# A change to a kernel

A Trainium2 kernel in raw Bass for eight cores. Each change is traced through the code before it is run; then its result is given, and at the end why.

## The inputs

From the reference program:

~~~python
D_MODEL = 2048
BATCH = 2
SEQ = 8192
DEPTH = 1
MIX_WIDTH = D_MODEL
HEAD_DIM = 128
POOL_WINDOWS = (2, 4, 8, 16)
N_POOL_GROUPS = len(POOL_WINDOWS)
POOL_WIDTH = MIX_WIDTH // 4
POOL_GROUP_DIM = POOL_WIDTH // N_POOL_GROUPS
ATTN_WIDTH = MIX_WIDTH - POOL_WIDTH
N_ATTN_HEADS = ATTN_WIDTH // HEAD_DIM
DILATION_PAIRS = ((128, 1), (512, 4), (2048, 16))
N_DIL_GROUPS = len(DILATION_PAIRS)
HEADS_PER_GROUP = N_ATTN_HEADS // N_DIL_GROUPS
BLOCK = 128
D_FF = ((8 * D_MODEL // 3 + 255) // 256) * 256
D_PLE = 256
NUM_BUCKETS = 32
MAX_EXACT = NUM_BUCKETS // 2
MAX_DISTANCE = 2048
EPS = 1e-6
NEG_INF = -1e30
IN_PROJ_WIDTH = POOL_WIDTH + 3 * ATTN_WIDTH
kernel_name = "hymba_pool_dilated_attn_swiglu_ple"
def setup_inputs(seed: int = 0) -> dict:
    key = jax.random.key(seed)
    ks = jax.random.split(key, 16)
    f32 = jnp.float32
    nrm = lambda k, shape, fan_in: jax.random.normal(k, shape, f32) * (fan_in ** -0.5)
    gain = lambda k, shape: 1.0 + 0.05 * jax.random.normal(k, shape, f32)
    return {
        "x": jax.random.normal(ks[0], (BATCH, SEQ, D_MODEL), f32),
        "p": jax.random.normal(ks[1], (DEPTH, BATCH, SEQ, D_PLE), f32),
        "rel_bias": 0.5 * jax.random.normal(ks[2], (NUM_BUCKETS, N_ATTN_HEADS), f32),
        "norm_mix_g": gain(ks[3], (DEPTH, D_MODEL)),
        "w_in": nrm(ks[4], (DEPTH, D_MODEL, IN_PROJ_WIDTH), D_MODEL),
        "pool_w": nrm(ks[5], (DEPTH, N_POOL_GROUPS, POOL_GROUP_DIM, POOL_GROUP_DIM), POOL_GROUP_DIM),
        "pool_scale": gain(ks[6], (DEPTH, POOL_WIDTH)),
        "w_out": nrm(ks[7], (DEPTH, MIX_WIDTH, D_MODEL), MIX_WIDTH),
        "norm_ffn_g": gain(ks[8], (DEPTH, D_MODEL)),
        "w_gate": nrm(ks[9], (DEPTH, D_MODEL, D_FF), D_MODEL),
        "w_up": nrm(ks[10], (DEPTH, D_MODEL, D_FF), D_MODEL),
        "w_down": nrm(ks[11], (DEPTH, D_FF, D_MODEL), D_FF),
        "norm_ple_g": gain(ks[12], (DEPTH, D_MODEL)),
        "w_ple_gate": nrm(ks[13], (DEPTH, D_MODEL, D_MODEL), D_MODEL),
        "w_ple_proj": nrm(ks[14], (DEPTH, D_PLE, D_MODEL), D_PLE),
        "final_norm_g": gain(ks[15], (D_MODEL,)),
    }
~~~

## The kernel

This version passes the check below. Parts that the changes do not touch are left out, as marked.

~~~python
import numpy as np
from contextlib import ExitStack
import concourse.bass as bass
import concourse.mybir as mybir
from concourse.bass_utils import run_bass_kernel_spmd
F32 = mybir.dt.float32
BF16 = mybir.dt.bfloat16
AF = mybir.ActivationFunctionType
ALU = mybir.AluOpType
NT = 2048
D = 2048
KC = 16
DFF = 5632
TT = 1024
EPS = 1e-6
QSCALE = float(128 ** -0.5)
NEG = -1e30
GD = (1, 4, 16)
NB = TT // 128
PARTS = ((0, 12), (12, 12), (24, 12), (36, 8))
G_FFN, G_PLE, G_FIN, G_MIX = range(4)
REGION = (1, 2, 3, 1, 0, 1, 2, 3)
RING3 = (0, 2, 3, 1)
def gate_order():
    units = [(2 * ap + e, b) for ap in range(2) for b in range(NB) for e in range(2)]
    order = []
    for n in range(len(units) + 2):
        if n < len(units):
            order.append(("pg",) + units[n])
        if n >= 2:
            order.append(("pp",) + units[n - 2])
    return order
GATES = gate_order()
class Signal:
    def __init__(self, nc, stack, name, counts):
        self.sem = stack.enter_context(nc.semaphore(name))
        self.value = 0
        self.at = counts.setdefault(name, {})
        self.counted = "end" in self.at
    def tick(self, event, by=1):
        self.value += by
        self.at[event] = self.value
        self.at["end"] = self.value
        return by
    def when(self, event="end"):
        return self.at[event] if self.counted else 1
def stream_order():
    order = [("T", 0), ("T", 1), ("V", 2, 0), ("T", 2), ("V", 2, 1), ("T", 3), ("V", 2, 2), ("V", 2, 3)]
    for j in range(4):
        order += [("K", 2, j, 0), ("T", 4 + j)]
    for c in range(1, 8):
        groups = [("K", 2, j, c) for j in range(4)]
        if c < 4:
            groups += [("V", 2, 4 * c + k) for k in range(4)]
        step = len(groups) // 4
        for n, key in enumerate(groups):
            order.append(key)
            if n % step == step - 1 and c < 7:
                order.append(("T", 4 * (c + 1) + n // step))
    order += [("V", 2, b) for b in range(16, 32)]
    return order
def head_groups(g, j):
    return [("K", g, j, c) for c in (4, 0, 1, 2, 3)] + [("Q", g, j, c) for c in range(4)]
def attention_order(g, fill, extra):
    order = []
    for k in range(36):
        order += [s for s in extra.get(k, ()) if s[0] in ("ST", "FB")]
        if 0 <= k - 2 < 32:
            order.append(("X", g, (k - 2) // 8, (k - 2) % 8))
        if 0 <= k - 4 < 32:
            order.append(("PV", g, (k - 4) // 8, (k - 4) % 8))
        if k < 32:
            order.append(("S", g, k // 8, k % 8))
        order += [s for s in extra.get(k, ()) if s[0] not in ("ST", "FB")]
        order += fill.get(k, ())
    return order
def spread(steps, slots):
    fill = {}
    for s, k in zip(steps, slots):
        fill.setdefault(k, []).append(s)
    return fill
def in_halves(steps):
    return [("H", s, part) for s in steps for part in range(2)]
def full_order():
    order = stream_order()
    order += [("Q", 2, 0, c) for c in range(4)]
    fill, extra = {}, {}
    for j in range(3):
        fill.update(spread(in_halves([("Q", 2, j + 1, c) for c in range(4)]), [8 * j + n for n in (0, 0, 1, 2, 3, 4, 5, 6)]))
    fill.update(spread(in_halves(head_groups(1, 0)), [24 + n for n in (0, 0, 1, 1, 2, 3, 3, 4, 4, 5, 6, 7, 7, 8, 9, 9, 10, 11)]))
    for j in range(4):
        extra[8 * j + 10] = [("ST", 2, j)]
    order += attention_order(2, fill, extra)
    order += [("V", 1, b) for b in range(20)]
    fill, extra = {}, {}
    for j in range(3):
        fill.update(spread(head_groups(1, j + 1), [8 * j + n for n in (0, 0, 1, 1, 2, 3, 4, 5, 6)]))
    fill.update(spread(head_groups(0, 0), (24, 25, 26, 27, 28, 31, 32, 33, 34)))
    for j in range(4):
        extra[8 * j + 10] = [("ST", 1, j)]
    order += attention_order(1, fill, extra)
    order += [("V", 0, b) for b in range(17)]
    fill, extra = {}, {}
    for j in range(3):
        fill.update(spread(head_groups(0, j + 1), [8 * j + n for n in (0, 0, 1, 1, 2, 3, 4, 5, 6)]))
    for j in range(4):
        extra.setdefault(8 * j + 10, []).append(("ST", 0, j))
        extra.setdefault(8 * j + 12, []).append(("FAC", j))
        for q in range(4):
            extra.setdefault(8 * j + 14 + q, []).append(("FB", j, q))
    pool = {
        24: [("UH",), ("U", 3, 0)], 25: [("U", 3, 1)], 26: [("U", 3, 2)], 27: [("U", 3, 3)],
        28: [("U", 2, 0), ("POST", 3, 0)], 29: [("POST", 3, 1), ("MIX", 3, 0)],
        30: [("U", 2, 1), ("POST", 3, 2), ("MIX", 3, 1)], 31: [("POST", 3, 3), ("MIX", 3, 2)],
        32: [("U", 2, 2), ("MIX", 3, 3)], 33: [("U", 2, 3)],
        34: [("U", 1, 0), ("POST", 2, 0)], 35: [("U", 1, 1), ("POST", 2, 1), ("MIX", 2, 0)],
        36: [("U", 1, 2), ("POST", 2, 2), ("MIX", 2, 1)], 37: [("U", 1, 3), ("POST", 2, 3), ("MIX", 2, 2)],
        38: [("U", 0, 0), ("MIX", 2, 3), ("POST", 1, 0)], 39: [("U", 0, 1), ("POST", 1, 1), ("MIX", 1, 0)],
        40: [("U", 0, 2), ("POST", 1, 2), ("MIX", 1, 1)], 41: [("U", 0, 3), ("POST", 1, 3), ("MIX", 1, 2)],
        42: [("MIX", 1, 3), ("POST", 0, 0), ("POST", 0, 1), ("MIX", 0, 0), ("POST", 0, 2), ("MIX", 0, 1),
             ("POST", 0, 3), ("MIX", 0, 2), ("MIX", 0, 3)],
    }
    for k in range(24, 36):
        fill.setdefault(k, []).extend(pool[k])
    order += attention_order(0, fill, extra)
    for k in range(36, 43):
        order += extra.get(k, [])
        order += pool[k]
    return order
def blocks_of(p):
    return 2 * p, 2 * p + 1
def key_tile(g, blk):
    return 2 * blk if g == 2 else blk // 4 * 5 + blk % 4 if g == 1 else blk
def value_tiles(g, blk):
    if g == 2:
        return blk, 16 + blk
    return key_tile(g, blk), key_tile(g, blk) + 1
def value_place(g, b):
    if g == 2:
        return b, b < 16, b % 16
    if g == 1:
        return (5 * b, True, b) if b < 4 else ((b - 4) // 4 * 5 + 1 + (b - 4) % 4, False, b - 4)
    return b, b == 0, b - 1
def build(counts):
    nc = bass.Bass("TRN2", target_bir_lowering=False)
    def din(name, shape):
        return nc.dram_tensor(name, shape, F32, kind="ExternalInput").ap()
    xh = din("xh", [2 * NT, D])
    pT_d = din("pT_in", [2, 128, NT])
    w_in = din("w_in", [D, 5120])
# ... lines 151 to 163 left out
    out_d = nc.dram_tensor("out", [NT, D], F32, kind="ExternalOutput").ap()
    num_d = nc.dram_tensor("num_d", [2, 4, 128, NT], F32, kind="Internal").ap()
    stat_d = nc.dram_tensor("stat_d", [3, 4, 2, 16, 128], F32, kind="Internal").ap()
    f_d = nc.dram_tensor("f_d", [4, 9, NT], BF16, kind="Internal").ap()
    mix_d = nc.dram_tensor("mix_d", [KC, 128, NT], BF16, kind="Internal").ap()
    x_halo = xh[0:NT, :].rearrange("(i r) f -> i r f", r=16)
    x_own = xh[NT:2 * NT, :].rearrange("(i r) f -> i r f", r=16)
    out_own = out_d.rearrange("(i r) f -> i r f", r=16)
    def wview(w, r0, nk, c0, ncols):
        return w[r0:r0 + nk * 128, c0:c0 + ncols].rearrange("(k p) n -> p k n", p=128)
    with ExitStack() as st:
        def sb(stack, name, shape, dt):
            return stack.enter_context(nc.sbuf_tensor(name, shape, dt))
        def signal(name):
            return Signal(nc, st, name, counts)
# ... lines 179 to 183 left out
        bank = [st.enter_context(nc.psum_tensor(f"bank{i}", [128, 512], F32)) for i in range(8)]
        wr = [None] * 4
        wr[0] = sb(st, "wr0", [128, 8192], BF16)
# ... lines 187 to 191 left out
        wr[1] = sb(st, "wr1", [128, 8192], BF16)
        with ExitStack() as sx:
            k2 = [sb(sx, f"k2_{j}", [128, 16, 2, 128], BF16) for j in range(2)]
        wr[2] = sb(st, "wr2", [128, 8192], BF16)
# ... lines 196 to 200 left out
        wr[3] = sb(st, "wr3", [128, 8192], BF16)
# ... lines 202 to 204 left out
        V = [None] * 3
# ... lines 206 to 212 left out
        with ExitStack() as sx:
            V[1] = sb(sx, "V1", [128, 20, 512], BF16)
            kb[1] = kb[3] = sb(sx, "kb1", [128, 20 * 128], BF16)
        num0 = [None] * 2
        with ExitStack() as sx:
            V[0] = sb(sx, "V0", [128, 17, 512], BF16)
# ... lines 219 to 221 left out
            low = sb(sx, "low", [128, 128], F32)
        hnT = sb(st, "hnT", [128, KC, TT], BF16)
        with ExitStack() as s2:
            with ExitStack() as sx:
# ... lines 226 to 229 left out
                t16 = sb(sx, "t16", [128, 16], F32)
            xnH = sb(s2, "xnH", [128, KC, 512], BF16)
            with ExitStack() as sx:
                x[0:2] = [sb(sx, f"x{i}", [128, D], F32) for i in range(2)]
# ... lines 234 to 237 left out
                rsx = sb(sx, "rsx", [128, 32], F32)
            mo = [None] * 2
            with ExitStack() as sx:
                mo[0] = sb(sx, "mo0", [128, NT], BF16)
# ... lines 242 to 246 left out
            P = [sb(s2, f"P{i}", [128, 512], BF16) for i in range(2)]
            PT = [sb(s2, f"PT{i}", [128, 512], BF16) for i in range(2)]
            with ExitStack() as sx:
                numq = [sb(sx, f"numq{i}", [128, 512], F32) for i in range(4)]
            num0[1] = sb(s2, "num1", [128, NT], F32)
            stat = [sb(s2, f"stat{i}", [128, 32], F32) for i in range(2)]
            stT = sb(s2, "stT", [32, 128], F32)
            uh = sb(s2, "uh", [128, 4, 16], F32)
        act = sb(st, "act", [128, 12 * TT], BF16)
        gbc = sb(st, "gbc", [128, D], F32)
        sg = [sb(st, f"sg{i}", [128, 512], F32) for i in range(3)]
        hb = [sb(st, f"hb{i}", [128, D], BF16) for i in range(2)]
        ss = sb(st, "ss", [128, 3, NB], F32)
        va = sb(st, "va", [128, 3, NB], F32)
        rs = sb(st, "rs", [128, 3, NB], F32)
        actv = act[:, :].rearrange("p (k n) -> p k n", k=12)
        pT = act[:, 8 * TT:10 * TT].rearrange("p (k n) -> p k n", k=2)
        wpp = [act[:, c0:c0 + D].rearrange("p (k n) -> p k n", k=2) for c0 in (10 * TT, 0)]
        const_sp = signal("const_sp")
        const_pool = signal("const_pool")
        const_dve = signal("const_dve")
        w_ld = [signal(f"w_ld{i}") for i in range(4)]
        x_in = [signal(f"x_in{i}") for i in range(4)]
        gmix_in = signal("gmix_in")
        mean_x = signal("mean_x")
        root_x = signal("root_x")
        hx_dve = signal("hx_dve")
        xT_act = signal("xT_act")
        xT_dve = signal("xT_dve")
        tail_pool = signal("tail_pool")
        fill = signal("fill")
        copy_act = signal("copy_act")
        copy_dve = signal("copy_dve")
        bm_in = [signal(f"bm_in{i}") for i in range(2)]
        bias_dve = signal("bias_dve")
        exp_act = signal("exp_act")
        pt_dve = signal("pt_dve")
        num_act = signal("num_act")
        num_out = [signal(f"num_out{i}") for i in range(4)]
        stat_out = signal("stat_out")
        fac_in = signal("fac_in")
# ... lines 288 to 302 left out
        wpp_in = signal("wpp_in")
        mix_in = [signal(f"mix_in{p}") for p in range(NB // 2)]
        h0_in = [signal(f"h0_in{a}") for a in range(4)]
        h_in = [signal(f"h_in{b}") for b in range(NB)]
        g_in = signal("g_in")
        p_in = signal("p_in")
        fill3 = signal("fill3")
        h_dve = signal("h_dve")
        mean_act = signal("mean_act")
        root_pool = signal("root_pool")
        gated_dve = signal("gated_dve")
        hb_dve = signal("hb_dve")
        hn_act = signal("hn_act")
        gate_act = signal("gate_act")
        prod_dve = signal("prod_dve")
        y_dve = signal("y_dve")
        o_out = [signal(f"o_out{i}") for i in range(2)]
        order = full_order()
        steps = [s[1] if s[0] == "H" else s for s in order if s[0] != "H" or s[2] == 1]
        pair_no = {s[1:]: n for n, s in enumerate(s for s in order if s[0] == "S")}
        head_no = {(g, j): (2 - g) * 4 + j for g in range(3) for j in range(4)}
        pool_no = {c: n for n, c in enumerate((3, 2, 1, 0))}
        last_pv = ("PV", 0, 3, 7)
        slot_of = {("K", 2): 0, ("V", 2): 1, ("Q", 2): 0, ("K", 1): 1, ("Q", 1): 2, ("V", 1): 0, ("K", 0): 3,
                   ("Q", 0): 0, ("V", 0): 1, ("U",): 2}
        def slab_of(s):
            return ("U",) if s[0] in ("U", "UH") else s[:2]
        def copier(s):
            if s[0] in ("Q", "U", "UH", "MIX"):
                return copy_act
            if s[0] == "ST":
                return copy_dve
            return copy_act if s[-1] % 2 == 0 else copy_dve
        last_copy = {}
        for s in steps:
            if s[0] in ("K", "Q", "V"):
                last_copy[(copier(s),) + (s[:2] if s[0] == "V" else s[:3])] = s
        def out_order(tt):
            if tt == 0:
                first = [(a, b) for a in range(2) for b in range(NB)]
            else:
                first = [(a, b) for b in range(NB) for a in range(2)]
            return first + [(a, b) for b in range(NB) for a in (2, 3)]
        slabs, groups3 = [], []
        for tt in range(NT // TT):
            slabs += [("out", tt, a) for a in range(4)]
            groups3 += [("out", tt, a, b) for a, b in out_order(tt)]
            for q, (f0, nf) in enumerate(PARTS):
                for fl in range(f0, f0 + nf):
                    if fl % 4 == 0:
# ... lines 353 to 358 left out
            groups3 += [(kind, tt, a, b) for kind, a, b in GATES]
        slab_no = {key: n for n, key in enumerate(slabs)}
        slab_last = {}
        for key in groups3:
# ... lines 363 to 368 left out
        units = [key for key in groups3 if key[0] in ("g", "pg")]
        unit_no = {key: n for n, key in enumerate(units)}
        def freed3(key):
            if key[0] in ("out", "dn"):
                return h_dve, key
            if key[0] in ("g", "pg"):
                return gate_act, key
            return (prod_dve, key) if key[0] == "u" else (gated_dve, key)
        def unit_end(unit):
            return (prod_dve, ("u",) + unit[1:]) if unit[0] == "g" else (h_dve, unit)
        place, before, reader = {}, {}, {}
        def put(key, n, sig, event):
            place[key] = n
            before[key] = reader.get(n)
            reader[n] = (sig, event)
# ... lines 384 to 408 left out
        for n, key in enumerate(groups3):
            put(key, n % 6, *freed3(key))
        def bank3(key):
            return bank[place[key]]
        def query_place(g, j, c):
            buf = qb[head_no[g, j] % 2][:, :]
            if g == 2:
                return buf.rearrange("p (r i) -> p r i", r=16)[:, :, 32 * c:32 * c + 32]
            if g == 1:
                return buf.rearrange("p (r b a i) -> p r b a i", r=4, b=4, a=4)[:, :, c, :, :]
            return buf.rearrange("p (b r i) -> p b r i", b=16, r=16)[:, 4 * c:4 * c + 4, :, :]
        def query_source(g, src):
            if g == 2:
                return src.rearrange("p (i r) -> p r i", r=16)
            if g == 1:
                return src.rearrange("p (i a r) -> p r a i", a=4, r=4)
            return src.rearrange("p (b i r) -> p b r i", b=4, r=16)
        def keys_of(g, j):
            return k2[j][:, :, :, :].rearrange("p r h i -> p (r h i)") if g == 2 else kb[head_no[g, j] - 4]
        def key_place(g, j, c):
            if g == 2:
                if c < 4:
                    return k2[j][:, 4 * c:4 * c + 4, 0, :]
                return k2[j][:, :, 1, 32 * (c - 4):32 * (c - 4) + 32]
            buf = kb[head_no[g, j] - 4]
            at = 0 if c == 4 else 1 + c
            if g == 1:
                return buf[:, :].rearrange("p (r b i) -> p r b i", r=4, b=5)[:, :, at, :]
            return buf[:, 0:128] if c == 4 else buf[:, 128 + 512 * c:640 + 512 * c]
        def key_source(g, c, src):
            if g == 2:
                return src.rearrange("p (r i) -> p r i", r=4) if c < 4 else src.rearrange("p (i r) -> p r i", r=16)
            if g == 1:
                return src.rearrange("p (i r) -> p r i", r=4)
            return src[:, 0:128] if c == 4 else src
        def sums_place(g, j, t):
            if g == 2:
                return numq[t % 4][:, :]
            if g == 1:
                return numq[t % 4][:, :].rearrange("p (a b i) -> p a b i", a=4, b=4)
            return num0[j % 2][:, :].rearrange("p (r b i) -> p r b i", r=16, i=8)[:, :, 4 * t:4 * t + 4, :]
        def sums_source(g, src):
            if g == 2:
                return src
            if g == 1:
                return src.rearrange("p (b a i) -> p a b i", a=4, b=4)
            return src.rearrange("p (b r i) -> p r b i", b=4, r=16)
        def tensor_program():
            pe = nc.tensor
            pe.wait_ge(const_pool.sem, const_pool.when("i"))
            seen = set()
            def group(key):
                if before[key]:
                    sig, event = before[key]
                    pe.wait_ge(sig.sem, sig.when(event))
                return bank[place[key]]
            def slab(s):
                key = slab_of(s)
                if key not in seen:
                    pe.wait_ge(w_ld[slot_of[key]].sem, w_ld[slot_of[key]].when(key))
                    seen.add(key)
                return wr[slot_of[key]][:, :].rearrange("p (k n) -> p k n", k=KC)
            def copied(kind, g, j=None):
                key = (kind, g) if j is None else (kind, g, j)
                for sig in (copy_act, copy_dve):
                    if (sig,) + key in last_copy:
                        pe.wait_ge(sig.sem, sig.when(last_copy[(sig,) + key]))
            def turned_x(n):
                pe.wait_ge(xT_act.sem, xT_act.when(n))
                pe.wait_ge(xT_dve.sem, xT_dve.when(n))
            for s in order:
                ks, opened = range(KC), None
                if s[0] == "H":
                    ks, opened, s = range(8 * s[2], 8 * s[2] + 8), s[2] == 1, s[1]
                if s[0] == "T":
                    n = s[1]
                    pe.wait_ge(hx_dve.sem, hx_dve.when(n))
                    for half in range(2):
                        bv = group(("T", n, half))[:, :].bitcast(BF16)
                        for k in range(8):
                            c = (8 * half + k) * 128
                            t = pe.transpose(bv[:, k * 128:(k + 1) * 128], hx[:, c:c + 128], identb[:])
                        t.then_inc(fill.sem, fill.tick(("T", n, half)))
                elif s[0] in ("K", "Q"):
                    kind, g, j, c = s
                    wv = slab(s)[:, :, j * 128:(j + 1) * 128]
                    if g == 2 and kind == "K":
                        turned_x(4 * c + 3)
                        src = xnT[:, :, REGION[c] * 512:(REGION[c] + 1) * 512]
                    elif c < 4:
                        src = xnT[:, :, c * 512:(c + 1) * 512]
                    else:
                        if s == ("K", 1, 0, 4):
                            pe.wait_ge(tail_pool.sem, tail_pool.when(15))
                        src = xnH[:, :, :] if g == 1 else xnH[:, :, 384:512]
                    bk = bank[place[s]] if opened else group(s)
                    bo = bk[:, 0:128] if g == 0 and c == 4 else bk[:, :]
                    for kc in ks:
                        t = pe.matmul(bo, wv[:, kc, :], src[:, kc], start=(kc == 0), stop=(kc == KC - 1))
                    if opened is not False:
                        t.then_inc(fill.sem, fill.tick(s))
                elif s[0] == "V":
                    _, g, b = s
                    wv = slab(s)
                    at, halo, n = value_place(g, b)
                    if g == 2:
                        turned_x(b)
                        c0 = REGION[b // 4] * 512 + b % 4 * 128
                        src = xnT[:, :, c0:c0 + 128] if halo else xnT[:, :, n:NT:16]
                    elif g == 1:
                        r, c0 = (n, 0) if halo else (n // 4, n % 4 * 512)
                        src = (xnH if halo else xnT)[:, :, c0 + r:c0 + 512:4]
                    else:
                        src = xnH[:, :, 384:512] if halo else xnT[:, :, n * 128:(n + 1) * 128]
                    bk = group(s)
                    for kc in range(KC):
                        t = pe.matmul(bk[:, :], src[:, kc], wv[:, kc, :], start=(kc == 0), stop=(kc == KC - 1))
                    t.then_inc(fill.sem, fill.tick(s))
                elif s[0] == "S":
                    _, g, j, p = s
                    if p == 0:
                        copied("Q", g, j)
                        copied("K", g, j)
                    bk = group(s)
                    keys = keys_of(g, j)
                    queries = qb[head_no[g, j] % 2]
                    for e, blk in enumerate(blocks_of(p)):
                        k0 = key_tile(g, blk) * 128
                        t = pe.matmul(bk[:, e * 256:(e + 1) * 256], queries[:, blk * 128:(blk + 1) * 128],
                                      keys[:, k0:k0 + 256], start=True, stop=True)
                    t.then_inc(fill.sem, fill.tick(s))
                elif s[0] == "X":
                    n = pair_no[s[1:]]
                    pe.wait_ge(exp_act.sem, exp_act.when(n))
                    bv = group(s)[:, :].bitcast(BF16)
                    for q in range(4):
                        t = pe.transpose(bv[:, q * 128:(q + 1) * 128], P[n % 2][:, q * 128:(q + 1) * 128], identb[:])
                    t.then_inc(fill.sem, fill.tick(s))
                elif s[0] == "PV":
# ... lines 548 to 551 left out
                    pe.wait_ge(pt_dve.sem, pt_dve.when(n))
                    sums = group(s) if p % 2 == 0 else bank[7]
                    for e, blk in enumerate(blocks_of(p)):
                        co = (p % 2 * 2 + e) * 128
                        for hh, tile in enumerate(value_tiles(g, blk)):
                            t = pe.matmul(sums[:, co:co + 128], V[g][:, tile, j * 128:(j + 1) * 128],
                                          PT[n % 2][:, e * 256 + hh * 128:e * 256 + (hh + 1) * 128],
                                          start=(hh == 0), stop=(hh == 1))
                    t.then_inc(fill.sem, fill.tick(s))
                elif s[0] == "ST":
# ... lines 562 to 564 left out
                    pe.wait_ge(exp_act.sem, exp_act.when(pair_no[g, j, 7]))
                    bk = group(s)
                    pe.transpose(bk[0:32, 0:128], stat[head_no[g, j] % 2][:, :], identf[:]
                                 ).then_inc(fill.sem, fill.tick(s))
                elif s[0] == "FB":
# ... lines 570 to 573 left out
                    for g in range(3):
                        bk = group(s + (g,))
                        pe.matmul(bk[:, :], sel[:, g, :], frow[q % 2][:, :], start=True, stop=True
                                  ).then_inc(fill.sem, fill.tick(s + (g,)))
                elif s[0] == "UH":
                    wv = slab(s)
                    bk = group(s)
                    for c in range(4):
                        for kc in range(KC):
                            t = pe.matmul(bk[:, c * 16:(c + 1) * 16], wv[:, kc, c * 128:(c + 1) * 128],
                                          xnH[:, kc, 496:512], start=(kc == 0), stop=(kc == KC - 1))
                    t.then_inc(fill.sem, fill.tick(s))
                elif s[0] == "U":
# ... lines 587 to 600 left out
            def slab3(key):
                n = slab_no[key]
                landed = w_ld[RING3[n % 4]]
                pe.wait_ge(landed.sem, landed.when(key))
                return wr[RING3[n % 4]]
            def by_token(key, src, b, wv, nk):
                bk = group(key)
                for kk in range(nk):
                    t = pe.matmul(bk[:, :], src[:, kk, :], wv[:, kk, :], start=(kk == 0), stop=(kk == nk - 1))
                t.then_inc(fill3.sem, fill3.tick(key))
            turned = [(pt_dve, "end"), (num_act, "end")]
            def turn(kind, tt, b):
                pe.wait_ge(hb_dve.sem, hb_dve.when((kind, tt, b)))
                for half in range(2):
                    for sig, event in turned[-2:]:
                        pe.wait_ge(sig.sem, sig.when(event))
                    bv = bank[6 + half][:, :].bitcast(BF16)
                    for k in range(8):
                        c = (8 * half + k) * 128
                        t = pe.transpose(bv[:, k * 128:(k + 1) * 128], hb[b % 2][:, c:c + 128], identb[:])
                    t.then_inc(fill3.sem, fill3.tick((kind, tt, b, half)))
                turned.append((hn_act, (kind, tt, b, 1)))
# ... lines 623 to 674 left out
        def scalar_program():
            sc = nc.scalar
            def mean_of_x(n):
                c = n // 4
                if c in (3, 5, 6, 7):
                    old = {3: 0, 5: 3, 6: 1, 7: 2}[c]
                    sc.wait_ge(fill.sem, fill.when(("V", 2, 4 * old + 3)))
                    sc.wait_ge(tail_pool.sem, tail_pool.when(4 * old + 3))
                sc.wait_ge(x_in[n % 4].sem, x_in[n % 4].when(n))
                c0 = REGION[c] * 512 + n % 4 * 128
                sc.activation(xnT[:, :, c0:c0 + 128], x[n % 4][:, :].rearrange("p (k n) -> p k n", k=KC), AF.Square,
                              scale=float(D ** -0.5), accum_out=ssx[:, n:n + 1]
                              ).then_inc(mean_x.sem, mean_x.tick(n))
            mean_of_x(0)
            mean_of_x(1)
            for s in steps:
# ... lines 691 to 693 left out
                    sc.wait_ge(fill.sem, fill.when(("T", n, 0)))
# ... lines 695 to 745 left out
                elif s[0] == "U":
# ... lines 747 to 750 left out
                    sc.wait_ge(fill.sem, fill.when(s))
                    sc.copy(u[:, 16 + 512 * m:528 + 512 * m], bank[place[s]][:, :]).then_inc(copy_act.sem, copy_act.tick(s))
                elif s[0] == "MIX":
                    _, c, q = s
# ... lines 755 to 769 left out
            def mean(kind, n, tt, b, after):
                sc.wait_ge(h_dve.sem, h_dve.when(after))
                if kind != "F" and b < 2:
                    sc.wait_ge(fill3.sem, fill3.when(("F" if kind == "P" else "P", tt, 6 + b, 1)))
                elif kind != "Y" and b >= 2:
                    sc.wait_ge(fill3.sem, fill3.when((kind, tt, b - 2, 1)))
                if mean_act.value:
                    sc.wait_ge(mean_act.sem, mean_act.value)
                sc.activation(hb[b % 2][:], h[:, b, :], AF.Square, scale=float(D ** -0.5),
                              accum_out=ss[:, n, b:b + 1]).then_inc(mean_act.sem, mean_act.tick((kind, tt, b)))
            def copy_turned(kind, tt, b):
                for half in range(2):
                    sc.wait_ge(fill3.sem, fill3.when((kind, tt, b, half)))
                    sc.copy(hnT[:, 8 * half:8 * half + 8, b * 128:(b + 1) * 128],
                            bank[6 + half][:, :].bitcast(BF16).rearrange("p (k n) -> p k n", k=8)
                            ).then_inc(hn_act.sem, hn_act.tick((kind, tt, b, half)))
            def nonlinear(key, func):
                u = unit_no[key]
                if u >= 3:
                    sig, event = unit_end(units[u - 3])
                    sc.wait_ge(sig.sem, sig.when(event))
                sc.wait_ge(fill3.sem, fill3.when(key))
                sc.activation(sg[u % 3][:], bank3(key)[:, :], func).then_inc(gate_act.sem, gate_act.tick(key))
# ... lines 793 to 819 left out
        def vector_program():
            ve = nc.vector
            ve.memset(minus_half[:], -0.5).then_inc(const_dve.sem, const_dve.tick("all"))
            def normed_x(n):
                if n == 0:
                    ve.wait_ge(gmix_in.sem, gmix_in.when())
                else:
                    ve.wait_ge(fill.sem, fill.when(("T", n - 1, 1)))
                ve.wait_ge(root_x.sem, root_x.when(n))
                ve.scalar_tensor_tensor(out=hx[:], in0=x[n % 4][:], scalar=rsx[:, n:n + 1], in1=gmix[:],
                                        op0=ALU.mult, op1=ALU.mult).then_inc(hx_dve.sem, hx_dve.tick(n))
            normed_x(0)
            for s in steps:
# ... lines 833 to 835 left out
                    ve.wait_ge(fill.sem, fill.when(("T", n, 1)))
# ... lines 837 to 875 left out
                elif s[0] == "ST":
# ... lines 877 to 879 left out
                    ve.wait_ge(fill.sem, fill.when(s))
                    ve.tensor_copy(stT[:, :], bank[place[s]][0:32, 0:128]).then_inc(copy_dve.sem, copy_dve.tick(s))
                elif s[0] == "FAC":
                    j = s[1]
                    def step(name):
                        return fac_dve.tick((j, name))
                    def done(name):
                        ve.wait_ge(fac_dve.sem, fac_dve.when((j, name)))
# ... lines 888 to 945 left out
                elif s[0] == "POST":
# ... lines 947 to 951 left out
                    def step(name):
                        return post_dve.tick((c, q, name))
                    def done(name):
                        ve.wait_ge(post_dve.sem, post_dve.when((c, q, name)))
# ... lines 956 to 965 left out
                    for stp in range(c + 1):
# ... lines 967 to 969 left out
                        ve.tensor_tensor(out=to[:, c0:528], in0=cur[:, c0:528], in1=cur[:, c0 - sh:528 - sh],
                                         op=ALU.add).then_inc(post_dve.sem, step(stp))
                        done(stp)
                        cur = to[:, :]
# ... lines 974 to 984 left out
                if s == ("V", 0, 16):
                    ve.wait_ge(fill.sem, fill.when(s))
                    for i in range(2):
                        t = ve.memset(frow[i][:, :], 0.0)
                    t.then_inc(frow_dve.sem, frow_dve.tick("all"))
            def add(key, a, b):
                hv = h[:, b, a * 512:(a + 1) * 512]
                ve.wait_ge(fill3.sem, fill3.when(key))
                ve.tensor_tensor(out=hv, in0=bank3(key)[:, :], in1=hv, op=ALU.add
                                 ).then_inc(h_dve.sem, h_dve.tick(key))
            def normed(kind, n, tt, b):
                if b == 0:
                    ve.wait_ge(g_in.sem, g_in.when((kind, tt)))
                ve.wait_ge(root_pool.sem, root_pool.when((kind, tt, b)))
                ve.scalar_tensor_tensor(out=hb[b % 2][:], in0=h[:, b, :], scalar=rs[:, n, b:b + 1], in1=gbc[:],
                                        op0=ALU.mult, op1=ALU.mult).then_inc(hb_dve.sem, hb_dve.tick((kind, tt, b)))
            def output(tt, b):
                if b == 0:
                    ve.wait_ge(g_in.sem, g_in.when(("Y", tt)))
                ve.wait_ge(root_pool.sem, root_pool.when(("Y", tt, b)))
                ve.scalar_tensor_tensor(out=h[:, b, :], in0=h[:, b, :], scalar=rs[:, 2, b:b + 1], in1=gbc[:],
                                        op0=ALU.mult, op1=ALU.mult).then_inc(y_dve.sem, y_dve.tick((tt, b)))
            for tt in range(NT // TT):
                for a, b in out_order(tt):
                    if tt == 0 and b == 0:
                        ve.wait_ge(h0_in[a].sem, h0_in[a].when())
                    elif tt and a == 0:
                        ve.wait_ge(h_in[b].sem, h_in[b].when(tt))
                    add(("out", tt, a, b), a, b)
                    if a == 3 and b >= 1:
                        normed("F", 0, tt, b - 1)
                normed("F", 0, tt, NB - 1)
                for q, (f0, nf) in enumerate(PARTS):
                    for fl in range(f0, f0 + nf):
                        for s in range(2):
# ... lines 1020 to 1026 left out
                    for ap in range(2):
                        for b in range(NB):
                            for a in (2 * ap, 2 * ap + 1):
                                add(("dn", tt, q, a, b), a, b)
                            if q == 3 and ap == 1 and b >= 1:
                                normed("P", 1, tt, b - 1)
                normed("P", 1, tt, NB - 1)
                for ap in range(2):
                    for b in range(NB):
                        for a in (2 * ap, 2 * ap + 1):
# ... lines 1037 to 1042 left out
                                             ).then_inc(gated_dve.sem, gated_dve.tick(kp))
                            ve.wait_ge(gated_dve.sem, gated_dve.when(kp))
                            ve.tensor_tensor(out=hv, in0=t[:], in1=hv, op=ALU.add
                                             ).then_inc(h_dve.sem, h_dve.tick(kg))
                        if ap == 1 and b >= 2:
                            output(tt, b - 2)
                output(tt, NB - 2)
                output(tt, NB - 1)
        def pool_program():
            po = nc.gpsimd
            def load_in(key, *waits):
                for sig, event in waits:
                    po.wait_ge(sig.sem, sig.when(event))
                c0 = 0 if key == ("U",) else 512 * (1 + "QKV".index(key[0]) * 3 + key[1])
                landed = w_ld[slot_of[key]]
                po.dma_start(out=wr[slot_of[key]][:, :].rearrange("p (k n) -> p k n", k=KC),
                             in_=wview(w_in, 0, KC, c0, 512)).then_inc(landed.sem, landed.tick(key, 16))
            po.dma_start(out=identb[:], in_=ident_d).then_inc(const_pool.sem, const_pool.tick("i", 16))
            load_in(("V", 2))
            load_in(("K", 2))
            po.wait_ge(const_dve.sem, const_dve.when())
            def tail(n):
                c0 = REGION[n // 4] * 512 + n % 4 * 128
                po.wait_ge(xT_act.sem, xT_act.when(n))
                po.wait_ge(xT_dve.sem, xT_dve.when(n))
                po.tensor_copy(xnH[:, :, n:512:16], xnT[:, :, c0 + 96:c0 + 128]
                               ).then_inc(tail_pool.sem, tail_pool.tick(n))
            for n in range(32):
                po.wait_ge(mean_x.sem, mean_x.when(n))
                po.tensor_scalar(vax[:, n:n + 1], ssx[:, n:n + 1], EPS, None, ALU.add
                                 ).then_inc(root_x.sem, root_x.tick(("+", n)))
                po.wait_ge(root_x.sem, root_x.when(("+", n)))
                po.tensor_tensor(out=rsx[:, n:n + 1], in0=vax[:, n:n + 1], in1=minus_half[:], op=ALU.pow
                                 ).then_inc(root_x.sem, root_x.tick(n))
                if 3 <= n < 19:
                    tail(n - 3)
            po.wait_ge(const_pool.sem, const_pool.when("i"))
            po.dma_start(out=sel[:], in_=sel_d).then_inc(const_pool.sem, const_pool.tick("s", 16))
            load_in(("Q", 2), (fill, ("K", 2, 3, 7)))
            load_in(("K", 1), (fill, ("V", 2, 31)))
            load_in(("Q", 1), (fill, ("S", 2, 1, 7)))
            load_in(("V", 1), (fill, ("Q", 2, 3, 3)))
            load_in(("K", 0), (fill, ("S", 2, 3, 7)))
            load_in(("Q", 0), (fill, ("V", 1, 19)))
            load_in(("V", 0), (fill, ("K", 1, 3, 3)))
            load_in(("U",), (fill, ("Q", 1, 3, 3)))
            def load_wpp(tt, half):
                po.dma_start(out=wpp[half], in_=wview(w_pp, 0, 2, half * TT, TT)
                             ).then_inc(wpp_in.sem, wpp_in.tick((tt, half), 16))
            def roots(kind, n, tt):
                for b in range(NB):
                    po.wait_ge(mean_act.sem, mean_act.when((kind, tt, b)))
                    po.tensor_scalar(va[:, n, b:b + 1], ss[:, n, b:b + 1], EPS, None, ALU.add
                                     ).then_inc(root_pool.sem, root_pool.tick(("+", kind, tt, b)))
                    po.wait_ge(root_pool.sem, root_pool.when(("+", kind, tt, b)))
                    po.tensor_tensor(out=rs[:, n, b:b + 1], in0=va[:, n, b:b + 1], in1=minus_half[:], op=ALU.pow
                                     ).then_inc(root_pool.sem, root_pool.tick((kind, tt, b)))
            for n, key in enumerate(slabs):
                slot = RING3[n % 4]
                if key == ("g", key[1], 1):
                    roots("F", 0, key[1])
# ... lines 1104 to 1117 left out
                else:
                    po.wait_ge(fill3.sem, fill3.when(slab_last[slabs[n - 4]]))
                landed, tt = w_ld[slot], key[1]
                if key[0] == "out":
                    src, nk = wview(w_out, 0, KC, key[2] * 512, 512), KC
# ... lines 1123 to 1139 left out
                po.dma_start(out=wr[slot][:, 0:nk * 512].rearrange("p (a b) -> p a b", a=nk), in_=src
                             ).then_inc(landed.sem, landed.tick(key, 16))
                if n == 0:
                    po.wait_ge(fill.sem, fill.when(("UH",)))
                    po.dma_start(out=poolw[:], in_=poolw_d).then_inc(poolw_in.sem, poolw_in.tick("all", 16))
                if n < 4:
                    po.wait_ge(fill.sem, fill.when(("U", 0, 3)))
                    po.dma_start(out=h[:, :, n * 512:(n + 1) * 512], in_=x_own[:, 0:NB, n * 512:(n + 1) * 512]
                                 ).then_inc(h0_in[n].sem, h0_in[n].tick("all", 16))
                if n == 3:
                    for s in end2:
                        po.wait_ge(s.sem, s.when())
            roots("Y", 2, NT // TT - 1)
        def sync_program():
            sy = nc.sync
            def load_x(n):
                if n >= 4:
                    sy.wait_ge(hx_dve.sem, hx_dve.when(n - 4))
                src = x_halo[:, n, :] if n < 16 else xh[n * 128:(n + 1) * 128, :]
                sy.dma_start(out=x[n % 4][:], in_=src).then_inc(x_in[n % 4].sem, x_in[n % 4].tick(n, 16))
            load_x(0)
            sy.dma_start(out=gmix[:], in_=gbc_d[G_MIX]).then_inc(gmix_in.sem, gmix_in.tick("all", 16))
            for n in range(1, 4):
                load_x(n)
# ... lines 1164 to 1168 left out
            def load_bm(m):
                g, j = heads[m]
                if m < 2:
                    sy.wait_ge(fill.sem, fill.when(("T", 31, 1)))
                else:
                    sy.wait_ge(bias_dve.sem, bias_dve.when(pair_no[heads[m - 2] + (7,)]))
                sy.dma_start(out=bm[m % 2][:], in_=bias_d[g, j]).then_inc(bm_in[m % 2].sem, bm_in[m % 2].tick(m, 16))
            def load_sums(j, q):
                if (j, q) >= (0, 2):
                    prev = (j, q - 2) if q >= 2 else (j - 1, q + 2)
                    sy.wait_ge(fin_dve.sem, fin_dve.when(prev + (2,)))
                sy.dma_start(out=nums[q % 2][:], in_=num_d[:, j, :, q * 512:(q + 1) * 512].rearrange("g p n -> p g n")
                             ).then_inc(nums_in[q % 2].sem, nums_in[q % 2].tick((j, q), 16))
                sy.dma_start(out=frow[q % 2][0:9, :], in_=f_d[j, :, q * 512:(q + 1) * 512]
                             ).then_inc(frow_in[q % 2].sem, frow_in[q % 2].tick((j, q), 16))
            load_bm(0)
            load_bm(1)
            for s in steps:
# ... lines 1187 to 1207 left out
                        sy.wait_ge(fill.sem, fill.when(("V", 0, 16)))
# ... lines 1209 to 1246 left out
                elif s == ("UH",):
                    sy.wait_ge(fill.sem, fill.when(s))
                    sy.dma_start(out=rcnt[:], in_=rcnt_d).then_inc(rcnt_in.sem, rcnt_in.tick("all", 16))
                elif s[0] == "MIX" and s[2] == 3:
                    c = s[1]
# ... lines 1252 to 1263 left out
            def load_h(tt, b):
                sy.dma_start(out=h[:, b, :], in_=x_own[:, tt * NB + b, :]).then_inc(h_in[b].sem, h_in[b].tick(tt, 16))
            def load_mix(tt, pair):
                c0 = tt * TT + pair * 256
                sy.wait_ge(fill3.sem, fill3.when(("pg", tt - 1, 3, 2 * pair + 1)))
                sy.dma_start(out=hnT[:, :, pair * 256:(pair + 1) * 256],
                             in_=mix_d[:, :, c0:c0 + 256].rearrange("k p n -> p k n")
                             ).then_inc(mix_in[pair].sem, mix_in[pair].tick(tt, 16))
            def load_gain(n, event):
                sy.dma_start(out=gbc[:], in_=gbc_d[n]).then_inc(g_in.sem, g_in.tick(event, 16))
# ... lines 1274 to 1301 left out
def _bucket(n):
    n = np.asarray(n, dtype=np.int32)
    nf = np.maximum(n, 1).astype(np.float32)
    large = 16 + (np.log(nf / np.float32(16)) / np.float32(np.log(2048 / 16)) * np.float32(16)).astype(np.int32)
    large = np.minimum(large, 31)
    return np.where(n < 16, n, large)
def _positions(g):
    p = np.arange(128)
    if g == 2:
        return p
    return 4 * (p % 32) + p // 32 if g == 1 else 16 * (p % 8) + p // 8
# ... lines 1313 to 1324 left out
        bk = _bucket(np.maximum(off, 0) * GD[g])
# ... lines 1326 to 1359 left out
_NC_CACHE = {}
def _get_nc():
    if "nc" not in _NC_CACHE:
        counts = {}
        build(counts)
        _NC_CACHE["nc"] = build(counts)
    return _NC_CACHE["nc"]
def kernel(**inputs):
    maps = _host_inputs(inputs)
    nc = _get_nc()
    res = run_bass_kernel_spmd(nc, maps, core_ids=list(range(8)))
    out = np.zeros((2, 4 * NT, D), np.float32)
    for c in range(8):
        b, qd = c // 4, c % 4
        out[b, qd * NT:(qd + 1) * NT] = np.asarray(res.results[c]["out"], dtype=np.float32)
    return out
~~~

## The check

Each version is built for the chip and then run in the instruction-level simulator with its race detector on. The run must end, and the outputs must be finite and agree with the reference within bounds. A version can fail by a data race, a semaphore race, a deadlock, NaN or inf, wrong values, a read of memory that it has not written, or a refusal by the build. The simulator fills memory that was never written with NaN and refuses most reads of bytes that still belong to an earlier tile. The race detector takes semaphore waits and drains, with what follows from them, as order. Queue order serves between TensorE's matmuls and transposes, except in the row-tile case below; on another engine it does not order a compute instruction's write after an earlier compute instruction's read, whatever the distance. It also counts as data races, when nothing orders them, two engines on one PSUM bank and 32-partition quadrant, reads included; two matmuls from different row tiles of one tiling mode into one bank and quadrant; and two Pool instructions in which different Q7 cores both read or both write the same 16 partitions, the cores being counted from each operand's start partition. A wait on an engine's compute instruction covers its earlier compute instructions. Most reads of SBUF or PSUM bytes last written under another tensor's name are refused, padding included.

## Change 1, to the kernel above

~~~diff
--- before.py
+++ after.py
@@ -44,10 +44,12 @@
         return by
     def when(self, event="end"):
         return self.at[event] if self.counted else 1
+def in_parts(steps):
+    return [("H", s, part, 4) for part in range(4) for s in steps]
 def stream_order():
-    order = [("T", 0), ("T", 1), ("V", 2, 0), ("T", 2), ("V", 2, 1), ("T", 3), ("V", 2, 2), ("V", 2, 3)]
-    for j in range(4):
-        order += [("K", 2, j, 0), ("T", 4 + j)]
+    order = [("T", n) for n in range(4)] + in_parts([("V", 2, n) for n in range(4)])
+    for n, s in enumerate(in_parts([("K", 2, j, 0) for j in range(4)])):
+        order += [s, ("T", 4 + n // 4)] if n % 4 == 3 else [s]
     for c in range(1, 8):
         groups = [("K", 2, j, c) for j in range(4)]
         if c < 4:
@@ -80,7 +82,7 @@
         fill.setdefault(k, []).append(s)
     return fill
 def in_halves(steps):
-    return [("H", s, part) for s in steps for part in range(2)]
+    return [("H", s, part, 2) for s in steps for part in range(2)]
 def full_order():
     order = stream_order()
     order += [("Q", 2, 0, c) for c in range(4)]
@@ -318,7 +320,7 @@
         y_dve = signal("y_dve")
         o_out = [signal(f"o_out{i}") for i in range(2)]
         order = full_order()
-        steps = [s[1] if s[0] == "H" else s for s in order if s[0] != "H" or s[2] == 1]
+        steps = [s[1] if s[0] == "H" else s for s in order if s[0] != "H" or s[2] == s[3] - 1]
         pair_no = {s[1:]: n for n, s in enumerate(s for s in order if s[0] == "S")}
         head_no = {(g, j): (2 - g) * 4 + j for g in range(3) for j in range(4)}
         pool_no = {c: n for n, c in enumerate((3, 2, 1, 0))}
@@ -477,9 +479,15 @@
                 pe.wait_ge(xT_act.sem, xT_act.when(n))
                 pe.wait_ge(xT_dve.sem, xT_dve.when(n))
             for s in order:
-                ks, opened = range(KC), None
+                ks, first, last = range(KC), True, True
                 if s[0] == "H":
-                    ks, opened, s = range(8 * s[2], 8 * s[2] + 8), s[2] == 1, s[1]
+                    _, s, part, n = s
+                    ks = range(KC // n * part, KC // n * (part + 1))
+                    first, last = part == 0, part == n - 1
+                    if n == 4:
+                        landed = w_ld[slot_of[s[:2]]]
+                        pe.wait_ge(landed.sem, landed.when((s[:2], part)))
+                        seen.add(s[:2])
                 if s[0] == "T":
                     n = s[1]
                     pe.wait_ge(hx_dve.sem, hx_dve.when(n))
@@ -501,11 +509,11 @@
                         if s == ("K", 1, 0, 4):
                             pe.wait_ge(tail_pool.sem, tail_pool.when(15))
                         src = xnH[:, :, :] if g == 1 else xnH[:, :, 384:512]
-                    bk = bank[place[s]] if opened else group(s)
+                    bk = group(s) if first else bank[place[s]]
                     bo = bk[:, 0:128] if g == 0 and c == 4 else bk[:, :]
                     for kc in ks:
                         t = pe.matmul(bo, wv[:, kc, :], src[:, kc], start=(kc == 0), stop=(kc == KC - 1))
-                    if opened is not False:
+                    if last:
                         t.then_inc(fill.sem, fill.tick(s))
                 elif s[0] == "V":
                     _, g, b = s
@@ -520,10 +528,11 @@
                         src = (xnH if halo else xnT)[:, :, c0 + r:c0 + 512:4]
                     else:
                         src = xnH[:, :, 384:512] if halo else xnT[:, :, n * 128:(n + 1) * 128]
-                    bk = group(s)
-                    for kc in range(KC):
+                    bk = group(s) if first else bank[place[s]]
+                    for kc in ks:
                         t = pe.matmul(bk[:, :], src[:, kc], wv[:, kc, :], start=(kc == 0), stop=(kc == KC - 1))
-                    t.then_inc(fill.sem, fill.tick(s))
+                    if last:
+                        t.then_inc(fill.sem, fill.tick(s))
                 elif s[0] == "S":
                     _, g, j, p = s
                     if p == 0:
@@ -1058,8 +1067,11 @@
                 po.dma_start(out=wr[slot_of[key]][:, :].rearrange("p (k n) -> p k n", k=KC),
                              in_=wview(w_in, 0, KC, c0, 512)).then_inc(landed.sem, landed.tick(key, 16))
             po.dma_start(out=identb[:], in_=ident_d).then_inc(const_pool.sem, const_pool.tick("i", 16))
-            load_in(("V", 2))
-            load_in(("K", 2))
+            for key in (("V", 2), ("K", 2)):
+                slot, c0 = slot_of[key], 512 * (1 + "QKV".index(key[0]) * 3 + 2)
+                for n in range(4):
+                    po.dma_start(out=wr[slot][:, n * 2048:(n + 1) * 2048].rearrange("p (k n) -> p k n", k=4),
+                                 in_=wview(w_in, n * 512, 4, c0, 512)).then_inc(w_ld[slot].sem, w_ld[slot].tick((key, n), 16))
             po.wait_ge(const_dve.sem, const_dve.when())
             def tail(n):
                 c0 = REGION[n // 4] * 512 + n % 4 * 128
~~~

### Trace

1. The diff, hunk by hunk.
 - `in_parts` is new: it makes `("H", s, part, 4)`, part-major over the given steps.
 - `stream_order`: T0 to T3, then V(2,0..3) in four parts, then K(2,0..3,0) in four parts with one of T4 to T7 after each part.
 - `in_halves` gains a fourth field, 2.
 - `steps` keeps an H entry when `s[2] == s[3] - 1`.
 - PE loop header: `ks`, `first`, `last`, and for n == 4 a wait on `w_ld` at `(s[:2], part)`, then `seen.add`.
 - K/Q and V branches: the bank is opened on `first`, and `fill` is ticked on `last`.
 - `pool_program`: V2 (wr[1], `w_ld[1]`) and K2 (wr[0], `w_ld[0]`) each load as four DMAs, each ticking 16.

2. Are the new slices the right bytes? The old load viewed wr as `[p, 16, 512]`. The new one writes columns n*2048 to (n+1)*2048, viewed as `[p, 4, 512]`, so k runs 4n to 4n+3. The source is rows n*512 for 4*128 rows, columns c0. For V2, c0 = 512*(1+6+2) = 4608; for K2, 512*(1+3+2) = 3072. Both equal the old `load_in` expression. Part p of the PE uses `range(4*p, 4*p+4)`, the same chunks. 16-bit offsets are aligned, and the fp32-to-BF16 cast is still issued from `nc.gpsimd`, which the Trainium skill's DMA page requires for a casting DMA. The addresses close.

3. Do the halves still work? For n = 2, `ks = range(8*part, 8*part+8)`, `first` at part 0, `last` at part 1: the old meaning. A plain step has both true and all 16 chunks. `start=(kc == 0)` falls only in part 0 and `stop` only in part 3 of a quarter. In `steps`, halves survive at part 1 and quarters at part 3, so each group appears once for the copiers.

4. Do the moved steps lose their data waits? V(2,b) still calls `turned_x(b)`, now on each part, and K(2,j,0) calls `turned_x(3)`. T0 to T3 precede all of them. T4 needs `hx_dve` 4, which the vector engine produces after `("T", 3, 1)`; that precedes T4 on PE. `mean_of_x(12)` waits on `fill` at V(2,3), still ticked early. Nothing is missing among the printed waits.

5. Are the interleaved accumulation groups in separate banks? Four V groups, then four K groups, are open together. If two shared a bank, the second `start` would clear the first group's bits. The assignment is in left-out lines 384 to 408. Whether it walks `order` at part 0 or `steps` at part 3 also decides whether K's `before` could name a copy of T4 to T6, which PE now issues after K opens. The existing halves show that an open group spread over other steps is supported, but the lines for a group of four are not printed, so no finding rests here.

6. Now the semaphore of the split load. Which waits exist on `w_ld[1]` early on? The pool queue issues, with no wait between:
 - n=0, V2 chunk 0: +16, event value 16
 - n=1: +16, value 32
 - n=2: +16, value 48
 - n=3: +16, value 64
 The same happens on `w_ld[0]` for K2. PE waits `pe.wait_ge(landed.sem, landed.when((s[:2], part)))`, hence >= 16 for part 0, >= 32 for part 1, >= 48 for part 2, >= 64 for part 3.

7. Can >= 16 be met by something other than chunk 0's sixteen increments? All four DMAs are in flight on one semaphore. By the Trainium skill's DMA page, each of up to 16 SDMA engines posts its own +1 for its share, and nothing orders DMAs across the engines. Suppose 15 engines finish chunk 0 and one of them also finishes its share of chunk 1: the count is 15 + 1 = 16 while the last engine's share of chunk 0 is still missing. That page states this exact arithmetic for two DMAs sharing one semaphore, and prescribes one semaphore per in-flight slot.

8. Does issue order on the one Pool queue close it? A ring's descriptors start in order per engine, but engines advance independently; the completion count is a sum over engines. So queue order does not bind >= 16 to chunk 0. Only the wait for 64 is unambiguous, because all four totals are needed. For parts 0 to 2 the waits at 16, 32 and 48 are ambiguous, on both slots. The two slots use different semaphores, so V2 and K2 do not mix.

9. Did the previous form have the same ambiguity? There `w_ld[1]` carried one V2 load, and the next load on that slot, `load_in(("K", 1), (fill, ("V", 2, 31)))`, is issued only after PE used V2, which had waited for it. One DMA at a time per semaphore. Elsewhere the printed code follows it too: `x_in` is four signals indexed n % 4, `h0_in` one per quarter, and `const_pool` waits for `"i"` before issuing `"s"`. The new load is thus the departure.

10. Would the consequence be only a data race? PE part 0 reads wr[1][:, 0:2048] after a wait that does not establish chunk 0, so its reads are also unordered with that write. Yet the root is the wait itself, which increments of chunks 1 to 3 can help meet. That is a semaphore fault, and it is present at the first `w_ld[1]` wait.

11. The remaining places. The later slab wait for `("V", 2)` is skipped because `seen` holds it after part 0, and PE's part 3 wait for 64 precedes every whole V(2,b), b >= 4. K2 likewise. `w_ld[1]` then stands at 64, and K1 ticks to 80. The two-pass `counts` supplies these values. PE's repeated waits cannot block, since the increments do come.

12. Weighing: slices, accumulation flags and later waits close on printed lines; bank placement is unseen and stays open. The fault met first is the wait for 16 on `w_ld[1]` with four DMAs in flight, followed by 32 and 48, and the same on `w_ld[0]`. It does not depend on timing for a checker that asks which increments may satisfy a wait. The forecast is a semaphore race, with a deadlock from unseen bank placement as the lesser possibility.

Verdict before the run: it fails with a semaphore race (chance of passing: 10 in 100).

### Result

The version failed with a semaphore race.

~~~text
SemaphoreRace: PE (I-118) waits for semaphore $104 w_ld1 >= 16, which can be met by Pool (I-24067) (incremented it to 16) and also by Pool (I-24070) (incremented it to 64): on hardware the wait may pass after either.
~~~

## Trying a fix

Steps 6 to 9 of the trace found this. PE (I-118) is the part 0 wait on `w_ld1` for 16. Pool (I-24067) is V2 chunk 0, value 16; Pool (I-24070) is chunk 3, value 64. `w_ld0` has the same slip for K2, so all eight chunks get their own semaphore.

~~~diff
--- before.py
+++ after.py
@@ -269,4 +269,5 @@
         const_dve = signal("const_dve")
         w_ld = [signal(f"w_ld{i}") for i in range(4)]
+        part_ld = {kind: [signal(f"part_ld{kind}{i}") for i in range(4)] for kind in "VK"}
         x_in = [signal(f"x_in{i}") for i in range(4)]
         gmix_in = signal("gmix_in")
@@ -486,5 +487,5 @@
                     first, last = part == 0, part == n - 1
                     if n == 4:
-                        landed = w_ld[slot_of[s[:2]]]
+                        landed = part_ld[s[0]][part]
                         pe.wait_ge(landed.sem, landed.when((s[:2], part)))
                         seen.add(s[:2])
@@ -1072,5 +1073,6 @@
                 for n in range(4):
                     po.dma_start(out=wr[slot][:, n * 2048:(n + 1) * 2048].rearrange("p (k n) -> p k n", k=4),
-                                 in_=wview(w_in, n * 512, 4, c0, 512)).then_inc(w_ld[slot].sem, w_ld[slot].tick((key, n), 16))
+                                 in_=wview(w_in, n * 512, 4, c0, 512)
+                                 ).then_inc(part_ld[key[0]][n].sem, part_ld[key[0]][n].tick((key, n), 16))
             po.wait_ge(const_dve.sem, const_dve.when())
             def tail(n):
~~~

Each of the eight semaphores receives one DMA, so its wait for 16 needs that chunk whole. `w_ld[1]` and `w_ld[0]` then start with K1 and Q1's neighbours in their slots through `load_in`, whose later values follow from the two-pass counts. Eight more semaphores should fit. The main risk is a deadlock that the race hid: the placing of four open groups rests on lines that are not printed. A pass is likely. Chance of passing: 77 in 100.

The patched version passed the check.

The pass confirms that one semaphore per chunk closes the race, and that the placing of the four open groups brings no deadlock in the simulator. The patched version was not run on a chip. All eight loads stay in flight, so no overlap is given up. The forecast's "K1 and Q1's neighbours" is wrong: `w_ld[1]` now starts with `("K", 1)` and `w_ld[0]` with `("Q", 2)`, while Q1 loads into slot 2.

## Why change 1 failed

The rule is on the Trainium skill's DMA page: a completion is up to 16 separate +1 writes from engines that finish independently, so a count on a semaphore shared by DMAs in flight names a chunk only at the full total. Before the change, one load at a time on each `w_ld` protected these reads.

A chip would be exposed too: that page reports stale data on trn2 from two DMAs sharing a semaphore. Here PE could multiply with weights not yet landed.

The trace in hindsight. The forecast of the trace was right. Steps 6 to 8 decided it, with 15 + 1 = 16 as the case where chunk 0 is incomplete. Step 9's contrast holds: `load_in(("K", 1), (fill, ("V", 2, 31)))` keeps one load at a time on `w_ld[1]`. Recounted, 4608 and 3072 match `load_in`.

Step 5 rested on left-out lines and stayed open; the patched version keeps the same interleaving, and its pass settles that doubt for the simulator. The "lesser possibility" of deadlock in step 12 is settled likewise.

To carry over. When one DMA is split into pieces that are waited on separately, check that each piece in flight has its own semaphore: a running count of 16, 32, 48 on a shared one does not say which piece has landed.
